# Two-layer hybrid attention trunk with routed experts and gated embeddings

A Trainium2 kernel in Tile, and a series of changes to it. Each change is traced through the code, then its result is given.

Each of two layers runs attention and gated projections, a layer norm, and a routed expert stage of 32 experts in eleven groups, all on 256 tokens. In the group loop the PE gathers token rows, `front` forms gate and up products in `gu`, `back` forms down products in `yp`, and `combine` adds them into the four `acc` banks of `ya`. Weights arrive by DMA into 47 arena places, each a one-slot tag, while `mm` has four PSUM banks and `hT` one slot. Tokens beyond an expert's 64 or 32 rows go through `rest`, inside a runtime `tc.If` whose body is scheduled as one unit. Semaphores and slot waits between engines are generated from each tile's accesses.

## The inputs

The reference program's inputs, by name, type and shape:

~~~text
x: float32 [1, 256, 1024]
p: float32 [2, 1, 256, 256]
positions: int32 [1, 256]
w_in: float32 [2, 1024, 5704]
diff_lambda: float32 [2, 4, 64]
diff_subln_g: float32 [2, 128]
w_branch_diff: float32 [2, 512, 1024]
w_branch_dsa: float32 [2, 512, 1024]
w_out: float32 [2, 1024, 1024]
ln1_g: float32 [2, 1024]
ln1_b: float32 [2, 1024]
w_route_group: float32 [2, 1024, 4]
b_route_group: float32 [2, 4]
w_route_expert: float32 [2, 1024, 32]
b_route_expert: float32 [2, 32]
w_exp_gate: float32 [2, 4, 8, 1024, 256]
w_exp_up: float32 [2, 4, 8, 1024, 256]
w_exp_down: float32 [2, 4, 8, 256, 1024]
w_ple: float32 [2, 256, 1024]
w_ple_gate: float32 [2, 1024, 1024]
ln2_g: float32 [2, 1024]
ln2_b: float32 [2, 1024]
~~~

## The kernel

This version passes the check below. Parts that the changes do not touch are left out, as marked.

~~~python
import math
from contextlib import ExitStack
import numpy as np
import concourse.bass as bass
import concourse.tile as tile
from concourse import mybir
from concourse.bass import ds
from concourse._compat import with_exitstack
F32 = mybir.dt.float32
F32R = mybir.dt.float32r
BF16 = mybir.dt.bfloat16
F16 = mybir.dt.float16
I32 = mybir.dt.int32
AF = mybir.ActivationFunctionType
OP = mybir.AluOpType
AX = mybir.AxisListType
PSUM = bass.MemoryType.PSUM
D = 1024
S = 256
DEPTH = 2
P = 128
KT = D // P
TT = S // P
HD = 64
ROT = 16
HALF = 8
THETA = 500000.0
TOPK = 64
NG, EPG = 4, 8
NE = NG * EPG
FE = 256
PLE = 256
EPS = 1e-5
NEG = -1e30
GONE = -3e38
TAKEN = -3.2e38
ALPHA = (2 * DEPTH) ** 0.25
FAR = 1000.0
NFIX = 6
NBIG = 12
SEC = ["iq", "sq", "sk", "sv", "dq", "dk", "dv", "ga0", "ga1", "gb0", "gb1"]
N_IN = 4 * len(SEC)
O_BR = N_IN
O_OUT = O_BR + 8
O_PLE = O_OUT + 8
O_PLG = O_PLE + 2
O_EXP = O_PLG + 8
N_SLOT = O_EXP + 6 * NE
class Arena:
    def __init__(self, n):
        self.n, self.clock, self.low = n, 0, n
        self.free_at = {b: b - n for b in range(n)}
    def take(self, load, young):
        assert self.free_at, "the arena is full"
        order = sorted(self.free_at, key=self.free_at.get)
        b = order[0] if load else order[max(0, len(order) - 1 - young)]
        del self.free_at[b]
        self.low = min(self.low, len(self.free_at))
        return b
    def give(self, b):
        self.clock += 1
        assert b not in self.free_at
        self.free_at[b] = self.clock
@with_exitstack
def tile_hybrid_trunk(ctx: ExitStack, tc: tile.TileContext, x_in, xT_in, pT_in, pos_in, ws, wik, wrt, lnv,
                      brt, lamv, sublnv, out, places=47, t2b=4, young=4, gsb=1, hTb=1, silb=2, nring=5, early=(4, 5, 6), nahead=4, apart=8, npre=36, wA=1, wB=1, wC=1, wD=1, wE=3, inorder=2, e0=2, e1=2,  nearly_=0, peng_=1, ifat=3, im=0, df=0, dh=15, nol=0, diag=1, rpool='0000', lastemb=1, lastat=6, pre_if=(4,5), npair=6, fh=False, fg=0, order=(0,1,2,6,3,7,4,8,5,9,10), engs=None, nemb=1, nwarm=9, nfine=2, nah=4, o1=False, o2=False, o3=True, o4=True, order2=True, pa=2, pb=7, f1=True):
    nc = tc.nc
    V, A, G = nc.vector, nc.scalar, nc.gpsimd
    class Tensor:
        last = None
        def matmul(self, *a, **k):
            self.last = nc.tensor.matmul(*a, **k)
        def transpose(self, *a, **k):
            self.last = nc.tensor.transpose(*a, **k)
    PE = Tensor()
    def behind(*instructions):
        c = ExitStack()
        for i in instructions:
            if i is not None:
                c.enter_context(tc.issue_after(i.ins))
        return c
    def in_turn():
        return tc.issue_after(PE.last.ins)
    cp = ctx.enter_context(tc.tile_pool(name="cp", bufs=1))
    wk = ctx.enter_context(tc.tile_pool(name="wk", bufs=2))
    ps = ctx.enter_context(tc.tile_pool(name="ps", bufs=4, space=PSUM))
    cnt = [0]
    def nm(s):
        cnt[0] += 1
        return f"{s}_{cnt[0]}"
    def acc():
        return ps.tile([P, 512], F32, tag="acc", bufs=4, name=nm("acc"))
    def bank():
        return ps.tile([P, 512], F32, tag="mm", bufs=4, name=nm("mm"))
    def wt(shape, dt, tag, bufs):
        return wk.tile(shape, dt, tag=tag, bufs=bufs, name=nm(tag))
    arena = Arena(places)
    class Held:
        def __init__(self, shape, dt=F32, load=False, place=None):
            self.b = arena.take(load, young) if place is None else place
            self.t = wk.tile([P, 1024], dt, tag=f"a{self.b}", bufs=1, name=nm("a"))
            if len(shape) == 2:
                names = "a b"
                self.v = self.t[:, :shape[0] * shape[1]].rearrange("p (a b) -> p a b", a=shape[0])
            else:
                self.v = self.t[:, :shape[0]]
        def free(self):
            arena.give(self.b)
    class Gathered:
        def __init__(self, held=True):
            self.h = Held([KT, P]) if held else None
            self.half = [self.h.v[:, 4 * i:4 * i + 4, :] if held else t2([P, 4, P]) for i in range(2)]
        def free(self):
            if self.h:
                self.h.free()
    def free(*hs):
        for h in hs:
            h.free()
    def load(l, i, shape):
        r = Held(shape, load=True)
        nc.sync.dma_start(r.t, ws[l, i])
        return r
    class Split:
        def __init__(self, nb):
            self.hi = [Held([4, S], F32R) for _ in range(nb // 4)]
            self.lo = [Held([4, S], F32R) for _ in range(nb // 4)]
        def get(self, k, t):
            ts = slice(t * P, (t + 1) * P)
            return self.hi[k // 4].v[:, k % 4, ts], self.lo[k // 4].v[:, k % 4, ts]
        def put(self, q, t, src):
            ts = slice(t * P, (t + 1) * P)
            split(self.hi[q].v[:, :, ts], self.lo[q].v[:, :, ts], src)
        def free(self):
            free(*self.hi, *self.lo)
    def t2(shape, dt=F32):
        return wt(shape, dt, "t2", t2b)
    def cuts(shape):
        t, at = t2(shape), [0]
        def cut(*shape, rows=P):
            n = math.prod(shape)
            c = t[:rows, at[0]:at[0] + n]
            at[0] += n
            assert at[0] <= 512
            names = "abc"[:len(shape)]
            return c.rearrange(f"p ({' '.join(names)}) -> p {' '.join(names)}", **dict(zip(names, shape)))
        return cut
    def bcast_load(src, offset, n, t):
        nc.sync.dma_start(t, bass.AP(tensor=src.tensor, offset=src.offset + offset, ap=[[0, P], [1, n]]))
    copied = [None, None]
    def split(hi, lo, src, eng=V):
        copied[0] = A.activation(hi, src, AF.Copy)
        copied[1] = eng.tensor_tensor(lo, src, hi, op=OP.subtract)
    if nwarm:
        z = t2([P, 512], BF16)
        V.memset(z, 0.0)
        b = bank()
        for _ in range(nwarm):
            PE.matmul(b, z[:, :P], z, start=True, stop=True)
        A.activation(wt([P, TT, 1], F32, "rs", 1)[:, 0], z[:, :1], AF.Sin)
    xT = Split(KT)
    ahead, ready = [], []
    nearly, peng = nearly_, peng_
    x0 = [Held([4, S]) for _ in range(2)]
    for k in range(0, KT, 2):
        w = Held([2, 512], load=True)
        ahead.append(w)
        step = 1 if k < nfine else 2
        for i in range(0, 2, step):
            c = slice(k % 4 + i, k % 4 + i + step)
            xv = x0[k // 4].v[:, c, :]
            nc.sync.dma_start(xv, xT_in[:, k + i:k + i + step, :])
            nc.sync.dma_start(w.t[:, i * 512:(i + step) * 512], ws[0, k // 2, :, i * 512:(i + step) * 512])
            split(xT.hi[k // 4].v[:, c, :], xT.lo[k // 4].v[:, c, :], xv)
    free(*x0)
    x = None
    identr = cp.tile([P, P], F32R, name="identr")
    ident = identr.bitcast(F32)
    identb = cp.tile([P, P], BF16, name="identb")
    trib = cp.tile([P, P], BF16, name="trib")
    onesb = cp.tile([P, P], BF16, name="onesb")
    cmb = cp.tile([P, S], BF16, name="cmb")
    iom = cp.tile([P, P], F16, name="iom")
    kbon = cp.tile([P, NE], F32, name="kbon")
    few = cp.tile([P, 8], F32, name="few")
    kid, mhalf, nlams = few[:, 0:2], few[:, 2:6], few[:, 6:6 + DEPTH]
    cs = cp.tile([P, TT, HALF], F32, name="cs")
    sn = cp.tile([P, TT, HALF], F32, name="sn")
    def causal(t):
        return cmb[:, P * (TT - 1 - t):]
    def constants():
# ... lines 191 to 229 left out
        PIF = 3.14159250259
# ... lines 231 to 238 left out
    def factors(lv):
        cut = cuts([P, 512])
        lp, le = cut(DEPTH, 2, HD), cut(DEPTH, 2)
        lvv = lv.v.rearrange("p (l a b d) -> p l a b d", l=DEPTH, a=2, b=2)
        for l in range(DEPTH):
            V.tensor_tensor(lp[:, l], lvv[:, l, :, 0, :], lvv[:, l, :, 1, :], op=OP.mult)
        lv.free()
        V.tensor_reduce(le, lp, axis=AX.X, op=OP.add)
        A.activation(le, le, AF.Exp)
        V.tensor_tensor(nlams, le[:, :, 1], le[:, :, 0], op=OP.subtract)
        for l in range(DEPTH):
            V.tensor_scalar(nlams[:, l:l + 1], nlams[:, l:l + 1], -(0.8 - 0.6 * math.exp(-0.3 * l)), None, op0=OP.add)
    def mm3(o, xs, wh, wl, start, stop):
        PE.matmul(o, xs[0], wh, start=start, stop=False)
        PE.matmul(o, xs[0], wl, start=False, stop=False)
        PE.matmul(o, xs[1], wh, start=False, stop=stop)
    def parts(w, ring=None, eng=V, old=False):
        if ring:
            ring.append(ring.pop(0))
        r = Held([2, 512], F32R, load=old, place=ring[-1] if ring else None)
        split(r.v[:, 0, :], r.v[:, 1, :], w, eng)
        return r
    def proj(l, first, nk, xs, apart=0, ahead=(), ready=()):
        o = [acc() for _ in range(TT)]
        late = []
        def mm(t, kt, w):
            mm3(o[t], xs.get(kt, t), w.v[:, 0, :], w.v[:, 1, :], kt == 0, kt == nk - 1)
        for s in range(nk // 2):
# ... lines 267 to 285 left out
        return o
    def small_T(o, xs, kt, wh, wl):
        hi, lo = xs.hi[kt // 4].v[:, kt % 4, :], xs.lo[kt // 4].v[:, kt % 4, :]
        PE.matmul(o, wh, hi, start=kt == 0, stop=False)
        PE.matmul(o, wl, hi, start=False, stop=False)
        PE.matmul(o, wh, lo, start=False, stop=kt == KT - 1)
    def transpose4(src, xs, q, t):
        b = bank()
        for j in range(4):
            PE.transpose(b[:, j * P:(j + 1) * P], src[:, j * P:(j + 1) * P], ident)
        xs.put(q, t, b.rearrange("p (j q) -> p j q", j=4))
    def wide(i, l):
        r = Held([D])
        nc.sync.dma_start(r.v[0:1], lnv[l, i:i + 1])
        G.partition_broadcast(r.v, r.v[0:1])
        return r
    def halves(x):
        return [[x[t].v[:, h * 512:(h + 1) * 512] for h in range(2)] for t in range(TT)]
    class Norm:
        def __init__(self, z, y, g, b, done, resid=None):
            self.z, self.y, self.g, self.b, self.done, self.resid = z, y, g, b, done, resid
            self.st = wt([P, TT, 2, 6], F32, "st", 1)
            self.mv = wt([P, TT, 2], F32, "mv", 1)
            self.rs = wt([P, TT, 1], F32, "rs", 1)
        def stats(self, t):
            for h in range(2):
                if self.resid:
                    self.resid(t, h)
                V.bn_stats(self.st[:, t, h, :], self.z[t][h])
            V.bn_aggr(self.mv[:, t, :], self.st[:, t])
            V.tensor_scalar(self.rs[:, t], self.mv[:, t, 1:2], EPS, None, op0=OP.add)
            return G.tensor_tensor(self.rs[:, t], self.rs[:, t], mhalf[:, :1], op=OP.pow)
        def apply(self, t, ordered=False):
            i = None
            for h in range(2):
                c = slice(h * 512, (h + 1) * 512)
                y = self.y[t].v[:, c]
                with behind(i if ordered else None):
                    V.scalar_tensor_tensor(y, self.z[t][h], self.mv[:, t, 0:1], self.g[:, c], op0=OP.subtract, op1=OP.mult)
                i = V.scalar_tensor_tensor(y, y, self.rs[:, t], self.b[:, c], op0=OP.mult, op1=OP.add)
                self.done(t, h)
            return i
    def rope(q, nh, E):
        cb = cs[:, :, None, :].to_broadcast([P, TT, nh, HALF])
        sb = sn[:, :, None, :].to_broadcast([P, TT, nh, HALF])
        qa, qb = q[:, :, :, 0:HALF], q[:, :, :, HALF:ROT]
        r = t2([P, 4, TT, 8, HALF])
        E.tensor_tensor(r[:, 0, :, :nh], qa, cb, op=OP.mult)
        E.tensor_tensor(r[:, 1, :, :nh], qb, sb, op=OP.mult)
        E.tensor_tensor(r[:, 2, :, :nh], qb, cb, op=OP.mult)
        E.tensor_tensor(r[:, 3, :, :nh], qa, sb, op=OP.mult)
        E.tensor_tensor(qa, r[:, 0, :, :nh], r[:, 1, :, :nh], op=OP.subtract)
        E.tensor_tensor(qb, r[:, 2, :, :nh], r[:, 3, :, :nh], op=OP.add)
    def heads_T(o, scale, late=False):
        q, qT = Held([TT, 512]), Held([4, S])
        for t in range(TT):
            A.activation(q.v[:, t, :], o[t], AF.Copy)
        rope(q.v.rearrange("p t (h d) -> p t h d", d=HD), 8, V)
        def turned_():
            for t in range(TT):
                b = bank()
                for j in range(4):
                    PE.transpose(b[:, j * P:(j + 1) * P], q.v[:, t, j * P:(j + 1) * P], ident)
                A.activation(qT.v[:, :, t * P:(t + 1) * P], b.rearrange("p (j q) -> p j q", j=4), AF.Copy, scale=scale)
            q.free()
# ... lines 351 to 356 left out
    for l in range(DEPTH):
# ... lines 358 to 435 left out
        def softmax_rows(b, per, nk, sums):
            mx = wt([P, 4], F32, "mx", 4)
            V.tensor_reduce(mx[:, :per], b.rearrange("p (a k) -> p a k", k=nk), axis=AX.X, op=OP.max, negate=True)
            e = t2([P, 512])
            for i in range(per):
                A.activation(e[:, i * nk:(i + 1) * nk], b[:, i * nk:(i + 1) * nk], AF.Exp, bias=mx[:, i:i + 1],
                             accum_out=sums[i])
            return e
        def keys_first(e, n):
            b = bank()
            for j in range(n):
                PE.transpose(b[:, j * P:(j + 1) * P], e[:, j * P:(j + 1) * P], ident)
            eT = t2([P, 512])
            A.activation(eT[:, :n * P], b[:, :n * P], AF.Copy)
            return eT
        def projected_values(o):
            r = Held([TT, 512])
            for t in range(TT):
                A.activation(r.v[:, t, :], o[t], AF.Copy)
            return r
# ... lines 456 to 520 left out
        def gate(h, i):
            g = Held([TT, 512])
            o = proj(l, 28 + 8 * i + 4 * h, KT, xT)
            for t in range(TT):
                A.activation(g.v[:, t, :], o[t], AF.Sigmoid)
            return g
        qs = float(HD ** -0.5)
        index_key()
        def then(o, *qs):
            for q in qs:
                if hasattr(q, "later"):
                    with in_turn():
                        q.later()
            return o
# ... lines 535 to 605 left out
        def add_mix(t, h):
            xv = x[t].v[:, h * 512:(h + 1) * 512]
            V.scalar_tensor_tensor(xv, xv, ALPHA, o[h][t], op0=OP.mult, op1=OP.add)
        wple = {}
        class Embed:
            def __init__(self, q):
                self.q = q
                self.w = [load(l, O_PLG + 2 * q + k4, [4, 256]) for k4 in range(2)]
                if q % 2 == 0:
                    wple[q // 2] = load(l, O_PLE + q // 2, [4, 256])
            def run(self, t):
                self.products(t)
                self.gate()
                self.add(t)
            def products(self, t, some=range(KT + 2)):
                q, ts = self.q, slice(t * P, (t + 1) * P)
                if 0 in some:
                    self.b = bank()
                b = self.b
                for k in some:
                    if k < KT:
                        PE.matmul(b[:, :256], xtT[k // 4].v[:, k % 4, ts], self.w[k // 4].v[:, k % 4, :], start=k == 0,
                                  stop=False)
                    else:
                        PE.matmul(b[:, 256:], pT[:, k - KT, ts], wple[q // 2].v[:, 2 * (q % 2) + k - KT, :], start=False,
                                  stop=k == KT + 1)
            def gate(self):
                b = self.b
                g = wt([P, 256], F32, "sil", silb)
                A.activation(g, b[:, :256], AF.Sigmoid)
                V.tensor_tensor(g, g, b[:, 256:], op=OP.mult)
                e = t2([P, 2, 256], F32R)
                split(e[:, 0, :], e[:, 1, :], g)
                self.e = e
            def add(self, t):
                q, e = self.q, self.e
                yq = ya[t][q // 2][:, (q % 2) * 256:(q % 2 + 1) * 256]
                for i in range(2):
                    PE.matmul(yq, identr, e[:, i, :], start=False, stop=False)
                if t == TT - 1:
                    free(*self.w)
                    if q % 2:
                        wple[q // 2].free()
        xtT = [Held([4, S]) for _ in range(2)]
        logits = bank()
        ya = [[acc() for _ in range(2)] for _ in range(TT)]
        alphai = wt([P, 2 * P], F32, "hT", hTb)[:, :P]
        V.tensor_scalar(alphai, ident, ALPHA, None, op0=OP.mult)
        emb = {0: Embed(0)}
        def turn(t, h):
            b = bank()
            for j in range(4):
                PE.transpose(b[:, j * P:(j + 1) * P], x[t].v[:, h * 512 + j * P:h * 512 + (j + 1) * P], ident)
            A.activation(xtT[h].v[:, :, t * P:(t + 1) * P], b.rearrange("p (j q) -> p j q", j=4), AF.Copy)
        def route(t, some=range(KT)):
            for k in some:
                PE.matmul(logits[:, t * 36:(t + 1) * 36], xtT[k // 4].v[:, k % 4, t * P:(t + 1) * P], wr36.v[:, k, :],
                          start=k == 0, stop=k == KT - 1)
        def residual(t, h):
            PE.matmul(ya[t][h], alphai, x[t].v[:, h * 512:(h + 1) * 512], start=True, stop=False)
        def normed(t, h):
            if t == 0:
                turn(t, h)
            elif h == 0:
                for f in (lambda: residual(0, 0), lambda: route(0), lambda: emb[0].products(0, range(0, wA)),
                          lambda: turn(1, 0)):
                    with in_turn():
                        f()
            else:
                for f in (lambda: emb[0].products(0, range(wA, wB)), lambda: turn(1, 1), lambda: route(1, range(4)),
                          lambda: emb[0].products(0, range(wB, wC)), lambda: route(1, range(4, KT)),
                          lambda: residual(0, 1), lambda: residual(1, 0), lambda: residual(1, 1)):
                    with in_turn():
                        f()
                if wD > wC:
                    with in_turn():
                        emb[0].products(0, range(wC, wD))
        norm = Norm(halves(x), x, lng.v, lnb.v, normed, add_mix)
        for t in range(TT):
            norm.stats(t)
            norm.apply(t, o1 and t == 1)
        free(lng, lnb, wr36)
        lv = logits[:, :TT * 36].rearrange("p (t n) -> p t n", t=TT)
# ... lines 689 to 727 left out
        def places_of(b, mask, cols):
            n = cols.stop - cols.start
            PE.matmul(b[:, 0:n], trib, mask[:, 0, :], start=True, stop=True)
            PE.matmul(b[:, n:2 * n], onesb, mask[:, 0, :], start=True, stop=False)
            PE.matmul(b[:, n:2 * n], trib, mask[:, 1, :], start=False, stop=True)
            V.scalar_tensor_tensor(posm[:, :, cols], mask, -FAR, b[:, :2 * n].rearrange("p (t e) -> p t e", t=TT),
                                   op0=OP.mult, op1=OP.add)
        groups = [[(r, 2, 64)] for r in range(0, 2 * npair, 2)]
        small = NBIG
        for r in range(2 * npair, NBIG):
            n = min(2, NE - small)
            groups.append([(r, 1, 64)] + ([(small, n, 32)] if n else []))
            small += n
        while small < NE:
            n = min(4, NE - small)
            groups.append([(small, n, 32)])
            small += n
        if order:
            groups = [groups[i] for i in order]
        def experts(gi):
            c = 0
            for r, n, w in groups[gi]:
                for i in range(n):
                    yield r + i, slice(c, c + w)
                    c += w
        def gather(gs, xg, halves=(0, 1)):
            for k4 in halves:
                b = bank()
                for k in range(4):
                    ks = slice((4 * k4 + k) * P, (4 * k4 + k + 1) * P)
                    for t in range(TT):
                        PE.matmul(b[:, k * P:(k + 1) * P], x[t].v[:, ks], gs[:, t, :], start=t == 0, stop=t == TT - 1)
                A.activation(xg.half[k4], b.rearrange("p (k s) -> p k s", k=4), AF.Copy)
        def ways(gs, weights, sT):
            b = bank()
            for t in range(TT):
                PE.transpose(b[:, t * P:(t + 1) * P], gs[:, t, :], ident)
            c = 2 * P
            for w in weights:
                n = w.shape[-1]
                for t in range(TT):
                    PE.matmul(b[:, c:c + n], gs[:, t, :], w[:, t, :], start=t == 0, stop=t == TT - 1)
                c += n
            V.tensor_copy(sT, b[:, :2 * P].rearrange("p (t q) -> p t q", t=TT))
            return b[:, 2 * P:c]
        marked = [None]
        def marks_of(gi):
            gs = wt([P, TT, P], F32, "gs", gsb)
            c = 0
            for r, n, w in groups[gi]:
                marked[0] = V.tensor_tensor(gs[:, :, c:c + n * w].rearrange("p t (e s) -> p t e s", e=n),
                                            iom[:, None, None, :w].to_broadcast([P, TT, n, w]),
                                            posm[:, :, r:r + n, None].to_broadcast([P, TT, n, w]), op=OP.is_equal)
                c += n * w
            return gs
        def ways_of(gi, gs):
            sT = wt([P, TT, P], F32R, "sT", 2)
            bw = ways(gs, [cw[:, :, r:r + n] for r, n, w in groups[gi]], sT)
            wsl = wt([P, 1], F32, "wsl", 3)
            for i, (r, sl) in enumerate(experts(gi)):
                V.tensor_copy(wsl[sl], bw[sl, i:i + 1])
            return sT, wsl
        def slots_of(gi):
            gs, xg = marks_of(gi), Gathered(gi >= fg)
            gather(gs, xg)
            return xg, *ways_of(gi, gs)
        b = bank()
        places = bank()
        with in_turn():
            for t in range(TT):
                PE.matmul(b[:NE, 0:NE], onesb[:, :NE], mkf[:, t, :], start=t == 0, stop=t == TT - 1)
            for t in range(TT):
                PE.matmul(b[:NE, NE:NE + 2], mkf[:, t, :], onesb[:, :2], start=t == 0, stop=t == TT - 1)
        with in_turn():
            places_of(places, mkf[:, :, :NFIX], slice(0, NFIX))
        gs = marks_of(0)
        with tc.issue_after(marked[0].ins):
            e8 = cut(TT, 8)
# ... lines 806 to 817 left out
            cbf = comb.rearrange("p t g e -> p t (g e)")
            first = Gathered(fh)
            key = cut(NE, rows=NE)
            V.scalar_tensor_tensor(key, b[:NE, 0:NE], float(NE), kbon[:NE], op0=OP.mult, op1=OP.add)
# ... lines 822 to 828 left out
            V.tensor_copy(cw[:, :, :NFIX], cbf[:, :, :NFIX])
        with in_turn():
            emb[0].products(0, range(wD, wE))
        with in_turn():
            gather(gs, first, (0,))
        b = bank()
        with in_turn():
            PE.matmul(b[0:1, 2 * NE:3 * NE], kid[:NE, 0:1], perm, start=True, stop=True)
            PE.matmul(b[0:1, 3 * NE:4 * NE], kcol[:, 0:1], perm, start=True, stop=True)
        ids = wt([1, NE + 1], I32, "ids", 1)
        cmi = ids[:, NE:]
        V.tensor_copy(ids[:, :NE], b[0:1, 2 * NE:3 * NE])
        over = cut(NE, rows=1)
        for c, n in (slice(0, NBIG), 64.0), (slice(NBIG, NE), 32.0):
            V.tensor_scalar(over[:, c], b[0:1, 3 * NE + c.start:3 * NE + c.stop], n, None, op0=OP.subtract)
        with in_turn():
            b2 = bank()
            for t in range(TT):
                PE.transpose(b2[:NE, t * P:(t + 1) * P], cbf[:, t, :], ident)
            combT = wt([P, S], F32, "hT", hTb)[:NE]
            A.activation(combT, b2[:NE, :S], AF.Copy)
        cmx = cut(1, rows=1)
        V.tensor_reduce(cmx, over, axis=AX.X, op=OP.max)
        V.tensor_scalar(cmx, cmx, 0.0, None, op0=OP.max)
        V.tensor_copy(cmi, cmx)
        mks = cut(TT, NE // 2).bitcast(BF16)
        def between():
            with in_turn():
                gather(gs, first, (1,))
            with in_turn():
                for t in range(TT):
                    PE.matmul(b[:, t * NE:(t + 1) * NE], combT[:, t * P:(t + 1) * P], perm, start=True, stop=True)
            with in_turn():
                r = ways_of(0, gs)
            ranked = el4.rearrange("p t g e -> p t (g e)")
            V.tensor_copy(ranked, b[:, :2 * NE].rearrange("p (t e) -> p t e", t=TT))
            V.tensor_scalar(mks, ranked, 0.0, None, op0=OP.is_gt)
            V.tensor_copy(cw[:, :, NFIX:], ranked[:, :, NFIX:])
            return r
        ranks, fetched = {}, {}
        def fetch(r, j):
            if r >= NFIX and r not in ranks:
                ranks[r] = nc.sync.value_load(ids[0:1, r:r + 1], min_val=0, max_val=NE - 1)
            fetched[r, j] = Held([2, 512], load=True)
            if r < NFIX:
                src = ws[l, O_EXP + 6 * r + j]
            else:
                src = ws[l, ds(O_EXP + 6 * ranks[r] + j, 1)].rearrange("o p n -> (o p) n")
            nc.sync.dma_start(fetched[r, j].t, src)
        def weights_of(gi, js):
            for j in js:
                for r, _ in experts(gi):
                    if (r, j) not in fetched:
                        fetch(r, j)
            return [[fetched.pop((r, j)) for r, _ in experts(gi)] for j in js]
        def hidden_act(gu, wsl, sil):
            A.activation(sil, gu[:, :FE], AF.Sigmoid)
            V.scalar_tensor_tensor(sil, sil, wsl, gu[:, :FE], op0=OP.mult, op1=OP.mult)
            V.tensor_tensor(sil, sil, gu[:, FE:], op=OP.mult)
            return sil
        def turned(sil, hT):
            b = bank()
            for f in range(2):
                PE.transpose(b[:, f * P:(f + 1) * P], sil[:, f * P:(f + 1) * P], ident)
            hT = hT.rearrange("p (f s) -> p f s", f=2)
            A.activation(hT, b[:, :2 * P].rearrange("p (f s) -> p f s", f=2), AF.Copy)
            return hT
        def halves_of(yp):
            y = t2([P, 512], F32R), t2([P, 512], F32R)
            split(*y, yp)
            return y
        def combine(y, sT, h, t, stop=False):
            PE.matmul(ya[t][h], sT[:, t, :], y[0], start=False, stop=False)
            PE.matmul(ya[t][h], sT[:, t, :], y[1], start=False, stop=stop)
        def rest(r, start, chunks):
            er = nc.sync.value_load(ids[0:1, ds(r, 1)], min_val=0, max_val=NE - 1)
            def weights(j):
                w = Held([2, 512])
                nc.sync.dma_start(w.t, ws[l, ds(O_EXP + 6 * er + j, 1)].rearrange("o p n -> (o p) n"))
                return w
            pe_ = wt([P, 2, TT, 1], F32, "ce", 1)
            pe_, ce = pe_[:, 0], pe_[:, 1]
            V.tensor_copy(pe_, posm[:, :, ds(r, 1)])
            V.tensor_copy(ce, cw[:, :, ds(r, 1)])
            for c in range(chunks):
                g1 = wt([P, TT, P], F32, "gs", gsb)
                for t in range(TT):
                    V.tensor_scalar(g1[:, t, :], iom, float(start + P * c), pe_[:, t, :], op0=OP.add, op1=OP.is_equal)
                xg = Gathered()
                gather(g1, xg)
                sT = t2([P, TT, P], F32R)
                bw = ways(g1, [ce], sT)
                wsl = wt([P, 1], F32, "wsl", 3)
                V.tensor_copy(wsl, bw)
                gu = bank()
                for j in range(4):
                    w = weights(j)
                    for k in range(2):
                        kt = 2 * j + k
                        PE.matmul(gu, xg.half[kt // 4][:, kt % 4, :], w.v[:, k, :], start=kt == 0, stop=kt == KT - 1)
                    w.free()
                xg.free()
                hT = turned(hidden_act(gu, wsl, t2([P, FE])), t2([P, 2 * P]))
                yp = [bank() for _ in range(2)]
                for f in range(2):
                    w = weights(4 + f)
                    for h in range(2):
                        PE.matmul(yp[h], hT[:, f, :], w.v[:, h, :], start=f == 0, stop=f == 1)
                    w.free()
                for h in range(2):
                    y = halves_of(yp[h])
                    for t in range(TT):
                        combine(y, sT, h, t)
        for gi in range(len(groups)):
            for j in range(6):
                for r, _ in experts(gi):
                    if r < NFIX:
                        fetch(r, j)
        for q in range(1, 1 + nemb):
            emb[q] = Embed(q)
        def strips(gi):
            for i, (_, sl) in enumerate(experts(gi)):
                for c in range(sl.start, sl.stop, 32):
                    yield i, slice(c, c + 32)
        def front(gi, xg, sT, wsl, between=None):
            wr = weights_of(gi, range(4))
            gu = bank()
            for kt in range(KT):
                for i, sl in strips(gi):
                    PE.matmul(gu[sl, :], xg.half[kt // 4][:, kt % 4, sl], wr[kt // 2][i].v[:, kt % 2, :],
                              start=kt == 0, stop=kt == KT - 1)
                if kt % 2:
                    free(*wr[kt // 2])
                if kt == KT // 2 - 1 and between:
                    sT, wsl = between()
            xg.free()
            return hidden_act(gu, wsl, wt([P, FE], F32, "sil", silb)), sT
        def back(gi, hT):
            ysplit.clear()
            ysplits.clear()
            wr = weights_of(gi, range(4, 6))
            if gi == last and l < DEPTH - 1:
                ahead.extend(load(l + 1, i, [2, 512]) for i in range(len(ahead), KT // 2))
                ready.extend(parts(r.v[:, k, :], eng=G) for r in ahead[:nearly] for k in range(2))
            ys = []
            for h in range(2):
                yp = bank()
                for f in range(2):
                    for i, sl in strips(gi):
                        PE.matmul(yp[sl, :], hT[:, f, sl], wr[f][i].v[:, h, :], start=f == 0, stop=f == 1)
                ys.append(halves_of(yp))
                ysplits.append(copied[0])
                ysplit.append(copied[1])
            free(*wr[0], *wr[1])
            return ys
        last = len(groups) - 1
        ysplit, ysplits, powers = [], [], []
        with in_turn():
            sil, sT = front(0, first, None, None, between)
        others = bank()
        with in_turn():
            places_of(others, mks[:, :, NFIX:], slice(NFIX, NE))
        def embeds(gi):
            if gi == e1:
                emb[0].products(0, range(wE, KT + 2))
                emb[0].gate()
                emb[0].add(0)
            if gi == e0:
                emb[0].run(1)
            if gi in early:
                q = 1 + early.index(gi)
                if q not in emb:
                    emb[q] = Embed(q)
                emb[q].run(0)
                if q < 3:
                    emb[q].run(1)
            if gi == lastat and (l == DEPTH - 1 or lastemb == 2):
                emb[3].run(1)
        def leftover(most):
            with tc.If(most > 0):
                with tc.For_i(0, NBIG, 1) as r:
                    rest(r, 64, 2)
                with tc.For_i(NBIG, NE, 1) as r:
                    rest(r, 32, 1)
        with in_turn():
            hT = turned(sil, wt([P, 2 * P], F32, "hT", hTb))
        with in_turn():
            slots = slots_of(1)
        for gi in range(len(groups)):
            if gi == ifat:
                most = nc.values_load(cmi[0:1, 0:1], min_val=0, max_val=S)
            here = lambda: tc.manual_schedule(engines={mybir.EngineType.PE})
            with here():
                after = front(gi + 1, *slots) if gi < last else None
            if gi == ifat:
                leftover(most)
            with here():
                ys = back(gi, hT)
                if gi + 2 <= last:
                    marks, slots = marks_of(gi + 2), Gathered(gi + 2 >= fg)
                    gather(marks, slots)
                if gi < last:
                    hT = turned(after[0], wt([P, 2 * P], F32, "hT", hTb))
                    for h in range(2):
                        for t in range(TT):
                            combine(ys[h], sT, h, t)
                    sT = after[1]
                embeds(gi)
                if gi + 2 <= last:
                    slots = slots, *ways_of(gi + 2, marks)
            if gi == last - 1:
                lng, lnb = wide(2, l), wide(3, l)
                xn = [Held([D]) for _ in range(TT)]
                if l < DEPTH - 1:
                    xT = Split(KT)
        free(*xtT)
        def finish(t, h):
            c = slice(h * 512, (h + 1) * 512)
            if l < DEPTH - 1:
                transpose4(xn[t].v[:, c], xT, h, t)
            else:
                nc.sync.dma_start(out[:, t, c], xn[t].v[:, c])
        norm = Norm(ya, xn, lng.v, lnb.v, finish)
        ends = []
        for t in range(TT):
            if t == 1 and l < DEPTH - 1 and lastemb < 2:
                with behind(ends[0] if f1 else None):
                    emb[3].gate()
                emb[3].add(1)
            for h in range(2):
                combine(ys[h], sT, h, t, True)
            if t == 0 and l < DEPTH - 1 and lastemb < 2:
                emb[3].products(1)
            with behind((ysplit[1] if o3 else None) if t == 0 else (copied[1] if order2 else None)):
                power = norm.stats(t)
            ends.append(power)
            ends[t:] = [norm.apply(t, o2)]
            powers.append(power)
        lasts = copied[:]
        if l < DEPTH - 1:
            for k in range(KT):
                with behind(ysplits[min(k, 1)], powers[0] if k >= pa else None, powers[1] if k >= pb else None):
                    ready.append(parts(ahead[k // 2].v[:, k % 2, :], eng=G, old=True))
            free(*ahead)
        free(lng, lnb, *x)
        x = xn
def lay_out(inputs):
# ... lines 1076 to 1080 left out
    off["ga0"], off["ga1"], off["gb0"], off["gb1"] = off["ga"], off["ga"] + 512, off["gb"], off["gb"] + 512
    ws = np.empty((DEPTH, N_SLOT, P, 1024), np.float32)
    wik = np.empty((DEPTH, P, KT, 72), np.float32)
    wrt = np.empty((DEPTH, P, KT, 36), np.float32)
    def rows(w):
        return w.reshape(-1, 2, P, w.shape[-1]).transpose(0, 2, 1, 3).reshape(-1, P, 1024)
    for l in range(DEPTH):
        for i, s in enumerate(SEC):
            ws[l, 4 * i:4 * i + 4] = rows(w_in[l][:, off[s]:off[s] + 512])
        for h in range(2):
            c = slice(h * 512, (h + 1) * 512)
            ws[l, O_BR + 4 * h:O_BR + 4 * h + 2] = rows(f["w_branch_diff"][l][:, c])
            ws[l, O_BR + 4 * h + 2:O_BR + 4 * h + 4] = rows(f["w_branch_dsa"][l][:, c])
# ... lines 1094 to 1097 left out
        e = ws[l, O_EXP:].reshape(NE, 6, P, 1024)
        gu = e[:, :4].reshape(NE, 4, P, 2, 2, FE)
        for j, n in enumerate(("w_exp_gate", "w_exp_up")):
            gu[:, :, :, :, j, :] = f[n][l].reshape(NE, 4, 2, P, FE).transpose(0, 1, 3, 2, 4)
        e[:, 4:] = f["w_exp_down"][l].reshape(NE, 2, P, D)
        wik[l] = w_in[l][:, off["ik"]:off["ik"] + 72].reshape(KT, P, 72).transpose(1, 0, 2)
        wrt[l] = np.concatenate([f["w_route_group"][l], f["w_route_expert"][l]], axis=1).reshape(KT, P, 36).transpose(1, 0, 2)
    return {
        "x_in": np.ascontiguousarray(x.reshape(TT, P, D).transpose(1, 0, 2)),
        "xT_in": np.ascontiguousarray(x.T.reshape(KT, P, S).transpose(1, 0, 2)),
        "pT_in": np.ascontiguousarray(f["p"].reshape(DEPTH, S, 2, P).transpose(0, 3, 2, 1)),
        "pos_in": np.ascontiguousarray(f["positions"].reshape(TT, P).T),
        "ws": ws,
        "wik": wik,
        "wrt": wrt,
        "lnv": np.ascontiguousarray(np.stack([f["ln1_g"], f["ln1_b"], f["ln2_g"], f["ln2_b"]], axis=1)),
        "brt": np.ascontiguousarray(np.concatenate([f["b_route_group"], f["b_route_expert"]], axis=1)),
        "lamv": np.ascontiguousarray(f["diff_lambda"].reshape(DEPTH, 4 * HD)),
        "sublnv": np.ascontiguousarray(f["diff_subln_g"]),
    }
def kernel(**inputs):
    import concourse.bacc as _bacc
    import concourse.tile as _tile
    from concourse import mybir as _mybir
    from concourse.bass_utils import run_bass_kernel_spmd as _run
    nc = _bacc.Bacc("TRN2", target_bir_lowering=False, num_devices=1)
    arrays = lay_out(inputs)
    args = [nc.dram_tensor(n, a.shape, _mybir.dt.from_np(a.dtype), kind="ExternalInput").ap() for n, a in arrays.items()]
    o = nc.dram_tensor("out", (P, TT, D), _mybir.dt.float32, kind="ExternalOutput").ap()
    with _tile.TileContext(nc) as tc:
        tile_hybrid_trunk(tc, *args, o)
    r = _run(nc, [arrays], core_ids=[0])
# ... lines 1130 to 1132 left out
~~~

## The check

Each version is built for the chip and then run in the instruction-level simulator with its race detector on. The run must end, and the outputs must be finite and agree with the reference within bounds. A version can fail by a data race (a PSUM bank conflict among them), a semaphore race, a deadlock, NaN or inf, wrong values, a read of memory that it has not written, or a refusal by the build. The simulator fills memory that was never written with NaN and refuses most reads of bytes that still belong to an earlier tile. Tile gives a tile its slot at its first write; tiles of one tag take their slots in the order in which the code first writes them, while other ready work may be reordered; a deadlock over slots is found when the kernel is built.

## Change 1, to the kernel above

~~~diff
--- before.py
+++ after.py
@@ -886,11 +886,11 @@
             V.scalar_tensor_tensor(sil, sil, wsl, gu[:, :FE], op0=OP.mult, op1=OP.mult)
             V.tensor_tensor(sil, sil, gu[:, FE:], op=OP.mult)
             return sil
-        def turned(sil, hT):
+        def turned(sil):
             b = bank()
             for f in range(2):
                 PE.transpose(b[:, f * P:(f + 1) * P], sil[:, f * P:(f + 1) * P], ident)
-            hT = hT.rearrange("p (f s) -> p f s", f=2)
+            hT = wt([P, 2 * P], F32, "hT", hTb).rearrange("p (f s) -> p f s", f=2)
             A.activation(hT, b[:, :2 * P].rearrange("p (f s) -> p f s", f=2), AF.Copy)
             return hT
         def halves_of(yp):
@@ -928,7 +928,7 @@
                         PE.matmul(gu, xg.half[kt // 4][:, kt % 4, :], w.v[:, k, :], start=kt == 0, stop=kt == KT - 1)
                     w.free()
                 xg.free()
-                hT = turned(hidden_act(gu, wsl, t2([P, FE])), t2([P, 2 * P]))
+                hT = turned(hidden_act(gu, wsl, t2([P, FE])))
                 yp = [bank() for _ in range(2)]
                 for f in range(2):
                     w = weights(4 + f)
@@ -946,49 +946,54 @@
                         fetch(r, j)
         for q in range(1, 1 + nemb):
             emb[q] = Embed(q)
-        def strips(gi):
-            for i, (_, sl) in enumerate(experts(gi)):
-                for c in range(sl.start, sl.stop, 32):
-                    yield i, slice(c, c + 32)
         def front(gi, xg, sT, wsl, between=None):
+            sl = [sl for _, sl in experts(gi)]
+            n = len(sl)
             wr = weights_of(gi, range(4))
             gu = bank()
             for kt in range(KT):
-                for i, sl in strips(gi):
-                    PE.matmul(gu[sl, :], xg.half[kt // 4][:, kt % 4, sl], wr[kt // 2][i].v[:, kt % 2, :],
-                              start=kt == 0, stop=kt == KT - 1)
+                for i in range(n):
+                    PE.matmul(gu[sl[i], :], xg.half[kt // 4][:, kt % 4, sl[i]],
+                              wr[kt // 2][i].v[:, kt % 2, :], start=kt == 0, stop=kt == KT - 1)
                 if kt % 2:
                     free(*wr[kt // 2])
                 if kt == KT // 2 - 1 and between:
                     sT, wsl = between()
             xg.free()
             return hidden_act(gu, wsl, wt([P, FE], F32, "sil", silb)), sT
-        def back(gi, hT):
+        def back(gi, sil, sT):
             ysplit.clear()
             ysplits.clear()
+            sl = [sl for _, sl in experts(gi)]
+            n = len(sl)
             wr = weights_of(gi, range(4, 6))
             if gi == last and l < DEPTH - 1:
                 ahead.extend(load(l + 1, i, [2, 512]) for i in range(len(ahead), KT // 2))
                 ready.extend(parts(r.v[:, k, :], eng=G) for r in ahead[:nearly] for k in range(2))
+            hT = turned(sil)
             ys = []
             for h in range(2):
                 yp = bank()
                 for f in range(2):
-                    for i, sl in strips(gi):
-                        PE.matmul(yp[sl, :], hT[:, f, sl], wr[f][i].v[:, h, :], start=f == 0, stop=f == 1)
-                ys.append(halves_of(yp))
+                    for i in range(n):
+                        PE.matmul(yp[sl[i], :], hT[:, f, sl[i]], wr[f][i].v[:, h, :], start=f == 0, stop=f == 1)
+                y = halves_of(yp)
                 ysplits.append(copied[0])
                 ysplit.append(copied[1])
+                ys.append(y)
+                for t in range(TT):
+                    if gi < last:
+                        combine(y, sT, h, t)
             free(*wr[0], *wr[1])
             return ys
         last = len(groups) - 1
         ysplit, ysplits, powers = [], [], []
         with in_turn():
-            sil, sT = front(0, first, None, None, between)
+            held = front(0, first, None, None, between)
         others = bank()
         with in_turn():
             places_of(others, mks[:, :, NFIX:], slice(NFIX, NE))
-        def embeds(gi):
+        for gi in range(len(groups)):
             if gi == e1:
                 emb[0].products(0, range(wE, KT + 2))
                 emb[0].gate()
@@ -1002,40 +1007,19 @@
                 emb[q].run(0)
                 if q < 3:
                     emb[q].run(1)
+            if gi == ifat:
+                most = nc.values_load(cmi[0:1, 0:1], min_val=0, max_val=S)
+            after = front(gi + 1, *slots_of(gi + 1)) if gi + 1 < len(groups) else None
+            if gi == ifat:
+                with tc.If(most > 0):
+                    with tc.For_i(0, NBIG, 1) as r:
+                        rest(r, 64, 2)
+                    with tc.For_i(NBIG, NE, 1) as r:
+                        rest(r, 32, 1)
             if gi == lastat and (l == DEPTH - 1 or lastemb == 2):
                 emb[3].run(1)
-        def leftover(most):
-            with tc.If(most > 0):
-                with tc.For_i(0, NBIG, 1) as r:
-                    rest(r, 64, 2)
-                with tc.For_i(NBIG, NE, 1) as r:
-                    rest(r, 32, 1)
-        with in_turn():
-            hT = turned(sil, wt([P, 2 * P], F32, "hT", hTb))
-        with in_turn():
-            slots = slots_of(1)
-        for gi in range(len(groups)):
-            if gi == ifat:
-                most = nc.values_load(cmi[0:1, 0:1], min_val=0, max_val=S)
-            here = lambda: tc.manual_schedule(engines={mybir.EngineType.PE})
-            with here():
-                after = front(gi + 1, *slots) if gi < last else None
-            if gi == ifat:
-                leftover(most)
-            with here():
-                ys = back(gi, hT)
-                if gi + 2 <= last:
-                    marks, slots = marks_of(gi + 2), Gathered(gi + 2 >= fg)
-                    gather(marks, slots)
-                if gi < last:
-                    hT = turned(after[0], wt([P, 2 * P], F32, "hT", hTb))
-                    for h in range(2):
-                        for t in range(TT):
-                            combine(ys[h], sT, h, t)
-                    sT = after[1]
-                embeds(gi)
-                if gi + 2 <= last:
-                    slots = slots, *ways_of(gi + 2, marks)
+            ys, sT = back(gi, *held), held[1]
+            held = after
             if gi == last - 1:
                 lng, lnb = wide(2, l), wide(3, l)
                 xn = [Held([D]) for _ in range(TT)]
~~~

The change drops the PE `manual_schedule` blocks, lets `turned` allocate `hT` for all callers including `rest`, runs `turned` and `combine` inside `back`, and issues matmuls per expert instead of per 32-row strip. Two things are to be checked: whether the single `hT` slot is free whenever `rest` writes it, and whether whole-expert slices accumulate in `gu` and `yp` without clearing each other's sums.

Tag `hT` has one slot (`hTb=1`). `alphai` is last read by `residual` and `combT` by the matmuls against `perm` in `between`, both ahead of the group loop. Inside it `hT = turned(sil)` stands in `back`, and its last readers are the `yp` matmuls of that same call. At `gi == ifat` = 3 the `tc.If` lies between `back(2)` and `back(3)`; what the groups leave live across it is `held` and `after`, two `sil` and two `sT` tiles, and `rest` takes both kinds from `t2`. Its own `hT` ends with its `yp` matmuls, before the next chunk. So the slot is free at each write.

With `npair=6` a group is two slices of 64 rows or four of 32, starting at multiples of 64 or 32. The Trainium skill's page "PSUM — Partial Sum Buffer" states that `first_mm` clears a bank only in the 32-partition quadrants the matmul writes. Each expert's `start` therefore touches its own quadrants alone, and eight `kt` terms sum in `gu`, two `f` terms in `yp`.

Verdict: it passes the check.

Result: the version passed the check.

## Change 2, on top of change 1

~~~diff
--- before.py
+++ after.py
@@ -63,7 +63,7 @@
         self.free_at[b] = self.clock
 @with_exitstack
 def tile_hybrid_trunk(ctx: ExitStack, tc: tile.TileContext, x_in, xT_in, pT_in, pos_in, ws, wik, wrt, lnv,
-                      brt, lamv, sublnv, out, places=47, t2b=4, young=4, gsb=1, hTb=1, silb=2, nring=5, early=(4, 5, 6), nahead=4, apart=8, npre=36, wA=1, wB=1, wC=1, wD=1, wE=3, inorder=2, e0=2, e1=2,  nearly_=0, peng_=1, ifat=3, im=0, df=0, dh=15, nol=0, diag=1, rpool='0000', lastemb=1, lastat=6, pre_if=(4,5), npair=6, fh=False, fg=0, order=(0,1,2,6,3,7,4,8,5,9,10), engs=None, nemb=1, nwarm=9, nfine=2, nah=4, o1=False, o2=False, o3=True, o4=True, order2=True, pa=2, pb=7, f1=True):
+                      brt, lamv, sublnv, out, places=47, t2b=4, young=4, gsb=1, hTb=1, silb=2, nring=5, early=(4, 5, 6), nahead=4, apart=8, npre=36, wA=1, wB=1, wC=1, wD=1, wE=3, inorder=2, e0=3, e1=3,  nearly_=0, peng_=1, ifat=3, im=0, df=0, dh=15, nol=0, diag=1, rpool='0000', lastemb=1, lastat=6, pre_if=(4,5), npair=6, fh=False, fg=0, order=(0,1,2,6,3,7,4,8,5,9,10), engs=None, nemb=1, nwarm=9, nfine=2, nah=4, o1=False, o2=False, o3=True, o4=True, order2=True, pa=2, pb=7, f1=True):
     nc = tc.nc
     V, A, G = nc.vector, nc.scalar, nc.gpsimd
     class Tensor:
@@ -1008,14 +1008,18 @@
                 if q < 3:
                     emb[q].run(1)
             if gi == ifat:
+                for j in pre_if:
+                    for r, _ in experts(gi):
+                        fetch(r, j)
+                if l < DEPTH - 1:
+                    ahead.extend(load(l + 1, i, [2, 512]) for i in range(nah))
                 most = nc.values_load(cmi[0:1, 0:1], min_val=0, max_val=S)
-            after = front(gi + 1, *slots_of(gi + 1)) if gi + 1 < len(groups) else None
-            if gi == ifat:
                 with tc.If(most > 0):
                     with tc.For_i(0, NBIG, 1) as r:
                         rest(r, 64, 2)
                     with tc.For_i(NBIG, NE, 1) as r:
                         rest(r, 32, 1)
+            after = front(gi + 1, *slots_of(gi + 1)) if gi + 1 < len(groups) else None
             if gi == lastat and (l == DEPTH - 1 or lastemb == 2):
                 emb[3].run(1)
             ys, sT = back(gi, *held), held[1]
~~~

The change sets `e0` and `e1` to 3, moves the leftover `tc.If` ahead of `front(gi + 1)`, and before it prefetches down weights and `nah` next-layer loads into `ahead`. Two things are to be checked: whether the arena's places suffice for the prefetched tiles, with each used later as loaded, and whether the tiles live across the `tc.If` leave `rest` the slots it needs.

Before the loop `fetch` takes 6 × 6 = 36 arena places at once. By the top of `gi == 3`, `front` and `back` of groups 0 to 2 have given back all 36, and `front(3)` its 16. The new lines take 4 experts × 2 = 8 for `pre_if` and, in the first layer, `nah` = 4 for `ahead`; `rest` needs two at a time and `front(4)` 8 + 1, at most 23. `back(3)` finds its eight keys in `fetched` and pops them. The loads enter `ahead` in the order in which `ahead[k // 2]` reads them, and with four there `range(len(ahead), KT // 2)` adds none.

The twelve prefetched tiles keep their own places, and `Arena.take` hands `rest` others. `held` keeps one `sil` and one `sT`; `rest` draws these from `t2`. `back(2)` has finished with `hT`, and `slots_of(4)` writes `gs` only after the block. `emb[0].gate()` reads its bank at the top of this iteration, needing nothing from the block, so all four `mm` banks are free for it.

Verdict: it passes the check.

Result: the version passed the check.

## Change 3, to the kernel above

~~~diff
--- before.py
+++ after.py
@@ -890,7 +890,7 @@
             b = bank()
             for f in range(2):
                 PE.transpose(b[:, f * P:(f + 1) * P], sil[:, f * P:(f + 1) * P], ident)
-            hT = hT.rearrange("p (f s) -> p f s", f=2)
+            hT = wt([P, 2 * P], F32, "hT", hTb).rearrange("p (f s) -> p f s", f=2)
             A.activation(hT, b[:, :2 * P].rearrange("p (f s) -> p f s", f=2), AF.Copy)
             return hT
         def halves_of(yp):
~~~

The change makes `turned` write a new tile of tag `hT` in place of the tile its caller passes, for the group loop and `rest` alike. Two things are to be checked: whether the one `hT` slot can be free when `rest` writes its tile inside `leftover`, and whether the tiles that callers still pass but nobody writes hold no slot.

`hT` for group 3 is written in iteration 2 by `hT = turned(after[0], wt([P, 2 * P], F32, "hT", hTb))` and read in iteration 3 by `back(gi, hT)`. Between them, at `gi == ifat`, stands `leftover(most)`. Its `rest` calls `turned`, which now writes a tile of tag `hT` instead of the `t2` tile passed to it. With `hTb=1` the tag has one slot, and group 3 holds it.

The `tc.If` is one unit and cannot start until that slot is free. The slot is freed by the matmuls of `back(3)` that read `hT`. They write `yp = bank()`, a tag `mm` tile whose first write must follow those of `rest`, which come earlier in the code. So `back(3)` waits for the block and the block waits for `back(3)`.

The tiles that callers still pass are created by `wt` or `t2` and never written. A slot is given at the first write, so they hold none. One live `hT` alone closes the circle.

Verdict: it deadlocks.

Result: the version deadlocked.

~~~text
DeadlockException: Deadlock detected!
Tile a_1128_5708 (needed by I-5709, InstDMACopy from kernel.py::121) is waiting for a slot of tag 'a3' of pool 'wk' (bufs=1); all of that tag's slots are held by a_277_1487.
Tile a_1131_5728 (needed by I-5729, InstDMACopy from kernel.py::121) is waiting for a slot of tag 'a37' of pool 'wk' (bufs=1); all of that tag's slots are held by a_278_1488.
Tile pT_1190_6003 (needed by I-6004, InstDMACopy from kernel.py::569) is waiting for a slot of tag 'pT' of pool 'wk' (bufs=1); all of that tag's slots are held by pT_276_1485.
Tile a_783_3982 (needed by I-3983, InstDMACopy from kernel.py::121) is waiting for a slot of tag 'a30' of pool 'wk' (bufs=1); all of that tag's slots are held by a_459_2308.
[cut]
~~~

## Change 4, to the kernel above

~~~diff
--- before.py
+++ after.py
@@ -63,7 +63,7 @@
         self.free_at[b] = self.clock
 @with_exitstack
 def tile_hybrid_trunk(ctx: ExitStack, tc: tile.TileContext, x_in, xT_in, pT_in, pos_in, ws, wik, wrt, lnv,
-                      brt, lamv, sublnv, out, places=47, t2b=4, young=4, gsb=1, hTb=1, silb=2, nring=5, early=(4, 5, 6), nahead=4, apart=8, npre=36, wA=1, wB=1, wC=1, wD=1, wE=3, inorder=2, e0=2, e1=2,  nearly_=0, peng_=1, ifat=3, im=0, df=0, dh=15, nol=0, diag=1, rpool='0000', lastemb=1, lastat=6, pre_if=(4,5), npair=6, fh=False, fg=0, order=(0,1,2,6,3,7,4,8,5,9,10), engs=None, nemb=1, nwarm=9, nfine=2, nah=4, o1=False, o2=False, o3=True, o4=True, order2=True, pa=2, pb=7, f1=True):
+                      brt, lamv, sublnv, out, places=47, t2b=4, young=4, gsb=1, hTb=1, silb=2, nring=5, early=(4, 5, 6), nahead=4, apart=8, npre=36, wA=1, wB=1, wC=1, wD=1, wE=3, inorder=2, e0=3, e1=3,  nearly_=0, peng_=1, ifat=3, im=0, df=0, dh=15, nol=0, diag=1, rpool='0000', lastemb=1, lastat=6, pre_if=(4,5), npair=6, fh=False, fg=0, order=(0,1,2,6,3,7,4,8,5,9,10), engs=None, nemb=1, nwarm=9, nfine=2, nah=4, o1=False, o2=False, o3=True, o4=True, order2=True, pa=2, pb=7, f1=True):
     nc = tc.nc
     V, A, G = nc.vector, nc.scalar, nc.gpsimd
     class Tensor:
~~~

The change sets `e0` and `e1` to 3, so the rest of `emb[0]` runs after `leftover` in the iteration where `gi == ifat`. Two things are to be checked: whether `rest` can run on the `mm` banks left while `emb[0].b` is live across `leftover`, and whether the partial sums in `emb[0].b` are intact when `products` resumes with `start=False`.

`emb[0].b` is first written during the norm, by `emb[0].products(0, range(0, wA))`, and last read in `gate`. With `e1=3` the remaining seven products and `gate` run in `embeds(3)`, after `leftover(most)`. One of four `mm` banks is thus held when the block is due. A chunk of `rest` writes seven `mm` tiles: two in `gather`, one in `ways`, `gu`, one in `turned`, two `yp`. They are more than the tag's four slots, and the `tc.If` starts as one unit, so it needs four free and finds three.

The fourth is freed by `gate`, which needs the remaining products. These stand under `with here():`, where `tc.manual_schedule`, going by its name and its `engines` argument, leaves the PE in code order, behind the `yp` matmuls of `back(3)`. That `yp = bank()` may take its first write only after the `mm` tiles of `rest`. The block waits for `gate`, and `gate` waits for the block.

The partial sums are safe: the bank stays with its tile, so no other `start` clears it. The build still ends in a deadlock.

Verdict: it deadlocks.

Result: the version deadlocked.

~~~text
DeadlockException: Deadlock detected!
Tile a_1114_5694 (needed by I-5695, InstDMACopy from kernel.py::121) is waiting for a slot of tag 'a3' of pool 'wk' (bufs=1); all of that tag's slots are held by a_277_1487.
Tile a_1117_5714 (needed by I-5715, InstDMACopy from kernel.py::121) is waiting for a slot of tag 'a37' of pool 'wk' (bufs=1); all of that tag's slots are held by a_278_1488.
Tile pT_1176_5989 (needed by I-5990, InstDMACopy from kernel.py::569) is waiting for a slot of tag 'pT' of pool 'wk' (bufs=1); all of that tag's slots are held by pT_276_1485.
Tile a_727_3736 (needed by I-3737, InstDMACopy from kernel.py::121) is waiting for a slot of tag 'a45' of pool 'wk' (bufs=1); all of that tag's slots are held by a_399_2078.
[cut]
~~~

## Change 5, on top of change 1

~~~diff
--- before.py
+++ after.py
@@ -63,7 +63,7 @@
         self.free_at[b] = self.clock
 @with_exitstack
 def tile_hybrid_trunk(ctx: ExitStack, tc: tile.TileContext, x_in, xT_in, pT_in, pos_in, ws, wik, wrt, lnv,
-                      brt, lamv, sublnv, out, places=47, t2b=4, young=4, gsb=1, hTb=1, silb=2, nring=5, early=(4, 5, 6), nahead=4, apart=8, npre=36, wA=1, wB=1, wC=1, wD=1, wE=3, inorder=2, e0=2, e1=2,  nearly_=0, peng_=1, ifat=3, im=0, df=0, dh=15, nol=0, diag=1, rpool='0000', lastemb=1, lastat=6, pre_if=(4,5), npair=6, fh=False, fg=0, order=(0,1,2,6,3,7,4,8,5,9,10), engs=None, nemb=1, nwarm=9, nfine=2, nah=4, o1=False, o2=False, o3=True, o4=True, order2=True, pa=2, pb=7, f1=True):
+                      brt, lamv, sublnv, out, places=47, t2b=4, young=4, gsb=1, hTb=1, silb=2, nring=5, early=(4, 5, 6), nahead=4, apart=8, npre=36, wA=1, wB=1, wC=1, wD=1, wE=3, inorder=2, e0=3, e1=3,  nearly_=0, peng_=1, ifat=1, im=0, df=0, dh=15, nol=0, diag=1, rpool='0000', lastemb=1, lastat=6, pre_if=(4,5), npair=6, fh=False, fg=0, order=(0,1,2,6,3,7,4,8,5,9,10), engs=None, nemb=1, nwarm=9, nfine=2, nah=4, o1=False, o2=False, o3=True, o4=True, order2=True, pa=2, pb=7, f1=True):
     nc = tc.nc
     V, A, G = nc.vector, nc.scalar, nc.gpsimd
     class Tensor:
~~~

The change sets `e0` and `e1` to 3 and `ifat` to 1, so the leftover block runs two groups earlier and `emb[0]` finishes after it. Two things are to be checked: whether `rest` has enough `mm` banks while `emb[0].b` is live across the `tc.If`, and whether `posm`, `cw`, `ids` and `cmi` are complete for every rank when the block runs at `gi == 1`.

`emb[0].b` takes an `mm` bank during the norm and keeps it until `gate` reads it at `gi == e1`, now 3. The `tc.If` now stands in iteration 1. A chunk of `rest` writes seven `mm` tiles (two in `gather`, one in `ways`, `gu`, one in `turned`, two `yp`), more than the tag's four slots. The block starts as a unit, so it needs four free and finds three.

`gate` cannot move ahead of it. Its `g` has tag `sil`, and first writes of a tag keep code order, so `g` follows the `sil` tile of `front(3)` from iteration 2. That tile is computed from a `gu = bank()` whose first write must follow the `mm` tiles of `rest`. The block waits for the bank, the bank for `gate`, `gate` for `front(3)`, and `front(3)` for the block.

`posm`, both parts of `cw`, `ids` and `cmi` are all written before the loop, by `places_of`, `between` and the copies above it, so they are complete at `gi == 1`. The bank count alone stops the build.

Verdict: it deadlocks.

Result: the version deadlocked.

~~~text
DeadlockException: Deadlock detected!
Tile a_1114_5484 (needed by I-5485, InstDMACopy from kernel.py::121) is waiting for a slot of tag 'a3' of pool 'wk' (bufs=1); all of that tag's slots are held by a_277_1487.
Tile a_1117_5504 (needed by I-5505, InstDMACopy from kernel.py::121) is waiting for a slot of tag 'a37' of pool 'wk' (bufs=1); all of that tag's slots are held by a_278_1488.
Tile pT_1176_5779 (needed by I-5780, InstDMACopy from kernel.py::569) is waiting for a slot of tag 'pT' of pool 'wk' (bufs=1); all of that tag's slots are held by pT_276_1485.
Tile a_688_3418 (needed by I-3419, InstDMACopy from kernel.py::121) is waiting for a slot of tag 'a45' of pool 'wk' (bufs=1); all of that tag's slots are held by a_399_2078.
[cut]
~~~
